# A change to a kernel

A Trainium2 kernel in raw Bass. Each change is traced through the code before it is run; then its result is given, and at the end why.

## The inputs

From the reference program:

~~~python
D_MODEL = 1024
BATCH = 1
SEQ = 128
DEPTH = 2
DEC_BATCH = 1
DEC_SEQ = 128
PAST_LEN = 128
GRID_W = 64
ROPE_BASE = 10000.0
HEAD_DIM = 64
A_HEADS = 6
A_KV_HEADS = 2
A_GROUP = A_HEADS // A_KV_HEADS
WINDOW = 128
WBLK = 128
B_HEADS = 4
NA_KH = 8
NA_KW = 16
C_HEADS = 6
C_Q_RANK = 256
C_KV_RANK = 128
C_NOPE = 64
C_ROPE = 32
C_V = 64
MIX_W = (A_HEADS + B_HEADS + C_HEADS) * HEAD_DIM
IN_WIDTHS = (A_HEADS * HEAD_DIM, A_KV_HEADS * HEAD_DIM, A_KV_HEADS * HEAD_DIM,
             B_HEADS * HEAD_DIM, B_HEADS * HEAD_DIM, B_HEADS * HEAD_DIM,
             C_Q_RANK, C_KV_RANK, C_ROPE)
IN_COLS = sum(IN_WIDTHS)
HEAD_SCALE = HEAD_DIM ** -0.5
C_SCALE = (C_NOPE + C_ROPE) ** -0.5
QBLK = 128
N_EXPERTS = 64
TOP_K = 6
MOE_GROUPS = 8
MOE_TOPK_GROUPS = 4
D_EXPERT = 256
D_SHARED = 256
ROUTED_SCALE = 2.5
MOE_BLK = 128
NEG = -1e30
EPS = 1e-6
kernel_name = "hybrid_dit_prefix_step"
~~~

## The kernel

This version passes the check below. Parts that the changes do not touch are left out, as marked.

~~~python
from contextlib import ExitStack
import numpy as np
import concourse.bass as bass
from concourse import mybir
F32 = mybir.dt.float32
BF16 = mybir.dt.bfloat16
I32 = mybir.dt.int32
ALU = mybir.AluOpType
ACT = mybir.ActivationFunctionType
AX = mybir.AxisListType
P = 128
DEPTH, D, T = 2, 1024, 128
KD = D // P
NG = 2
HD, NH = 64, 16
A_H, A_KV, B_H, C_H = 6, 2, 4, 6
A_GROUP = A_H // A_KV
CQ, CKV, CR, CN = 256, 128, 32, 64
CD = CN + CR
WIDTHS = (A_H * HD, A_KV * HD, A_KV * HD, B_H * HD, B_H * HD, B_H * HD, CQ, CKV, CR)
OFF = [sum(WIDTHS[:i]) for i in range(len(WIDTHS) + 1)]
O_QA, O_KA, O_VA, O_QB, O_KB, O_VB, O_CQ, O_CKV, O_KR, IN_COLS = OFF
NZ = IN_COLS // 4
HEAD_SCALE = HD ** -0.5
C_SCALE = CD ** -0.5
GRID_W, NA_KH, NA_KW = 64, 8, 16
ROWS = T // GRID_W
EPS = 1e-6
# ... lines 29 to 32 left out
XU = 32
# ... lines 34 to 38 left out
STEPS = len(ORDER)
# ... lines 40 to 46 left out
SLOT = 6144
NSLOT = 4
CHUNK = 2048
NCH = NSLOT * SLOT // CHUNK
# ... lines 51 to 58 left out
LOADS = chunk_loads()
LIGHT = min(u for kind, u in ORDER if kind == "Q")
PLACE = list(range(LIGHT)) + list(range(LIGHT + 2, E)) + [LIGHT, LIGHT + 1]
KEYT = 3
KH = A_KV + B_H + C_H
PAIRS = A_GROUP + B_H // 2
QSLOTS, KSLOTS = PAIRS + C_H, 1 + B_H // 2 + C_H
TURN = (0, 1, 2, 11, 3, 4, 5, 10, 6, 13, 8, 15, 7, 12, 9, 14)
# ... lines 67 to 73 stand in the diff
    t = np.arange(T)
    row, col = (t // GRID_W).astype(np.float32), (t % GRID_W).astype(np.float32)
    k = np.zeros((P, C_COLS), np.float32)
    for at, dim in ((C_ROT64, HD), (C_ROT32, CR)):
# ... lines 78 to 103 left out
def backbone(nc, I, consts, skew, rows, O):
    y_prompt, y_sample, new_ak, new_av, new_bk, new_bv, new_ckv, new_kr = O
    ctx = ExitStack()
    with ctx:
        def sb(name, shape, dt=F32):
            return ctx.enter_context(nc.sbuf_tensor(name, shape, dt))
# ... lines 110 to 121 left out
        def sem(name):
            return ctx.enter_context(nc.semaphore(name))
        ring_buf = sb("ring", [P, NSLOT * SLOT])
        ring = ring_buf[:].rearrange("p (q w) -> p q w", q=NSLOT)
        xt = sb("xt", [P, KD, NG * T])
        ht = sb("ht", [P, KD, NG * T])
        wide = sb("wide", [P, NG, D])
        z = sb("z", [P, NG, IN_COLS])
        h2 = z[:].rearrange("p t c -> p (t c)")[:, 0:NG * D].rearrange("p (t d) -> p t d", t=NG)
        tbl = sb("tbl", [P, C_COLS])
        ones = sb("ones", [P, P])
        mhalf = sb("mhalf", [P, 4])
        vec_rows = sb("vec_rows", [V_ROWS, DEPTH, P])
        colsl = sb("colsl", [P, DEPTH, V_ROWS])
        csilu = sb("csilu", [P, KD, 32])
        ada_sb = sb("ada_sb", [P, 512])
        ctanh = sb("ctanh", [P, NG, KD])
        modl = sb("modl", [P, DEPTH, 48, NG])
# ... lines 140 to 145 stand in the diff
        w_uq = sb("w_uq", [P, 2, C_H * CD])
# ... lines 147 to 154 left out
        st = sb("st", [P, 4])
# ... lines 156 to 158 left out
        heads = sb("heads", [P, 2 * CHUNK])
# ... lines 160 to 190 left out
        we = route_view([NG, E])
# ... lines 192 to 196 left out
        fin = plan_view([E], XU)
# ... lines 198 to 200 left out
        oneh = plan_view([XU], E)
# ... lines 202 to 220 left out
        ysb = moe_view([D])
# ... lines 222 to 227 stand in the diff
        ps = ctx.enter_context(nc.psum_tensor("ps", [P, 8, 512], F32))
        ident = tbl[:, C_ID:C_ID + P]
        xview = ps[:, 0:4, :].rearrange("p b (c n) -> p (b c) n", c=2)
        cache_ak, cache_av = cache[:, 0:128], cache[:, 128:256]
# ... lines 232 to 273 stand in the diff
            return (first[l + 1] * SLOT // CHUNK + n) % NCH
        def half_of(c):
            return ring_buf[:, c * CHUNK:(c + 1) * CHUNK].rearrange("p (k f) -> p k f", k=KD)
        def down_of(c):
            return ring_buf[:, c * CHUNK:(c + 1) * CHUNK].rearrange("p (k d) -> p k d", k=2)
        sh_gate_up = heads[:].rearrange("p (g k f) -> p g k f", g=2, k=KD)
# ... lines 280 to 287 stand in the diff
        def landed(l, n):
# ... lines 289 to 295 stand in the diff
        NSG = len(score_groups)
# ... lines 297 to 328 left out
        def copy_set(eng, n, on_act):
# ... lines 330 to 339 left out
            else:
                d, at = (P, i) if kind == "q" else (CD, PAIRS + i)
                scale = HEAD_SCALE if kind == "q" else C_SCALE
                m = min(2, PAIRS - i) if kind == "q" else 2
                dst = qt[0:d, at:at + m, :, :]
                src = ps[0:d, bank, 0:m * NG * T].rearrange("p (s t n) -> p s t n", s=m, t=NG)
            if on_act:
                eng.activation(dst, src, ACT.Copy, scale=scale).then_inc(S["qk_a"], 1)
            else:
# ... lines 349 to 371 stand in the diff
                        kinds = [LOADS[j][0] for j in range(len(LOADS) - NCH, len(LOADS))
                                 if chunk_of(l - 1, j) // (SLOT // CHUNK) == q]
                        for part, signal in (("gate", "gl"), ("up", "gu"), ("down", "y1")):
                            if part in kinds:
                                sp.wait_ge(S[signal], done)
                    if i >= NSLOT:
                        before = es[i - NSLOT]
                        if before[0] == "ada":
# ... lines 380 to 385 stand in the diff
                        sp.dma_start(dst[:, 0:(k1 - k0) * 2048].rearrange("p (k n) -> p k n", k=k1 - k0),
                                     I["w_ada"][al, k0 * P:k1 * P, third * 2048:(third + 1) * 2048]
# ... lines 388 to 395 stand in the diff
                        sp.dma_start(dst[:, 0:4 * D].rearrange("p (k n) -> p k n", k=4),
                                     w_out[k0 * P:(k0 + 4) * P, :].rearrange("(k p) n -> p k n", p=P)
                                     ).then_inc(s_ring[q], 16)
                def settle():
                    sp.sem_inc(s_sp, 1)
# ... lines 401 to 427 left out
                for i, (kind, u) in enumerate(ORDER):
# ... lines 429 to 445 left out
                    for part in PARTS:
                        for e in range(FEW[kind]):
                            part_b, step_b, _ = LOADS[n - NCH]
                            if (part_b, step_b) != waited:
                                sp.wait_ge(S[used_by[part_b]], steps_done(step_b))
                                settle()
                                waited = (part_b, step_b)
# ... lines 453 to 458 stand in the diff
                for dst, src in ((w_uq[:], I["c_w_uq"][l].rearrange("(k p) n -> p k n", p=P)),
                                 (w_ukv[:], I["c_w_ukv"][l]),
                                 (w_router[:], I["router_w"][l].rearrange("(k p) n -> p k n", p=P)),
                                 (rbias[:], I["router_bias"][l:l + 1, :].to_broadcast([P, E])),
                                 (kvg[:], I["c_kv_norm_g"][l:l + 1, :].to_broadcast([P, CKV])),
                                 (sink[:, 0:8].rearrange("p (j a) -> p j a", j=2)[:, :, 0:A_GROUP],
                                  I["a_sink"][l:l + 1, :].rearrange("o (j a) -> o j a", j=2)
                                  .to_broadcast([P, 2, A_GROUP])),
                                 (cache_ak, I["cache_a_k"][0, l].rearrange("t h d -> t (h d)")),
                                 (cache_av, I["cache_a_v"][0, l].rearrange("t h d -> t (h d)")),
                                 (cache_bk, I["cache_b_k"][0, l].rearrange("t h d -> t (h d)")),
                                 (cache_bv, I["cache_b_v"][0, l].rearrange("t h d -> t (h d)")),
                                 (cache_ckv, I["cache_c_kv"][0, l]),
                                 (cache_kr, I["cache_c_krope"][0, l])):
                    pool.dma_start(dst, src).then_inc(s_small, 16)
            def bias_table(l):
                for h in range(B_H):
                    for r in range(3):
# ... lines 477 to 479 left out
                        src = I["b_rpb"][l, h, rr:rr + 1, :].to_broadcast([GRID_W, RPB_C])
                        pool.dma_start(out, src).then_inc(s_skew1, 16)
            pool.memset(ones[:], 1.0).then_inc(s_set, 1)
            pool.memset(mhalf[:], -0.5).then_inc(s_set, 1)
# ... lines 484 to 500 stand in the diff
                for r in range(ROWS):
                    for c in range(ROWS):
                        rr = c - r + ROWS - 1
                        src = bass.AP(skew.tensor, skew.offset + rr * BB + NA_KW - 1,
                                      [[BW, GRID_W], [3 * BB, B_H], [1, GRID_W]])
                        pool.dma_start(bias_b[r * GRID_W:(r + 1) * GRID_W, :, c * GRID_W:(c + 1) * GRID_W],
                                       src).then_inc(s_bias, 16)
# ... lines 508 to 523 left out
                pool.tensor_tensor(rs[:], ms[:], mhalf[:, 0:NG], ALU.pow).then_inc(S["rs"], 1)
                pool.wait_ge(s_shift, 16 * (l + 1))
                pool.wait_ge(s_out, 96 * (l + 1))
                for t in range(NG):
                    pool.wait_ge(S["h2_a"], 2 * l + t + 1)
                    pool.tensor_tensor(h2[:, t, :].rearrange("p (b c a) -> p c a b", b=KD, c=KD),
                                       wide[:, t, :].rearrange("p (c a b) -> p c a b", b=KD, c=KD),
                                       shift_rows.rearrange("p (c g a b) -> p g c a b", g=NG, b=KD, c=KD)[:, t],
                                       ALU.add).then_inc(S["h2"], 1)
                if l + 1 < DEPTH:
# ... lines 534 to 556 stand in the diff
                    last = squares_of(k, b)
                if i == 3:
                    last.then_inc(S["ssq"], 1)
# ... lines 560 to 565 left out
            def spread(n, b):
# ... lines 567 to 577 stand in the diff
                for k in range(*ADA_K[part]):
                    for q in range(4):
                        o = (k - ADA_K[part][0]) * 2048 + q * 512
                        last = pe.matmul(ps[32 * q:32 * q + 32, 7, :], csilu[:, k, :], ring[:, slots[l][ent], o:o + 512],
                                         start=(k == 0), stop=(k == KD - 1))
                last.then_inc(S["ada_mm"], 1)
            def ada_turn(n):
                pe.wait_ge(S["ada_c"], n + 1)
# ... lines 586 to 605 stand in the diff
                        if k == 4:
                            pe.wait_ge(S["ht_a"], l + 1)
                        order = [(t, n) for t in range(NG) for n in range(4)] if k < KD - 1 else \
                            [(0, 3), (1, 3)] + [(t, n) for t in range(NG) for n in range(3)]
# ... lines 610 to 619 stand in the diff
                                elif n == 2:
                                    last.then_inc(S["z_mm"] if t == 0 else S["win_mm"], 1)
                    if i < NWIN - 1:
                        last.then_inc(S["win_mm"], 1)
# ... lines 624 to 967 left out
                done, xdone = again + done, again + xdone
                pe.wait_ge(S["xga"], done + (LOOP + l + 1))
                pe.wait_ge(S["xgb"], done + (LOOP + l + 1))
                for _ in gather(done + (LOOP + l + 1)):
                    pass
                for i in range(LOOP, STEPS):
# ... lines 974 to 987 stand in the diff
            def then(ins):
                own[0] += 1
                ins.then_inc(s_act, 1)
# ... lines 991 to 1010 stand in the diff
                    for g in range(NG):
                        last = act.activation(ht[:, c, g * T:(g + 1) * T], ht[:, c, g * T:(g + 1) * T], ACT.Identity,
                                              scale=gs1[:, c, g:g + 1], bias=mod[:, c, g:g + 1])
                last.then_inc(S["ht_a"], 1)
                act.wait_ge(S["zl_mm"], l + 1)
                for t in range(NG):
                    act.activation(wide[:, t, 0:CQ], ps[:, 4 * t + 3, O_CQ - 3 * NZ:O_CKV - 3 * NZ], ACT.Square,
                                   accum_out=st[:, t:t + 1])
# ... lines 1019 to 1116 left out
                act.wait_ge(S["more"], l + 1)
# ... lines 1118 to 1120 left out
                done = again + done
                copy_second(done + (LOOP + l + 1))
                with act.Fori(LOOP, STEPS - 1) as r:
# ... lines 1124 to 1133 stand in the diff
            def then(ins):
                own[0] += 1
# ... lines 1136 to 1142 stand in the diff
                dve.wait_ge(S["rs"], n)
# ... lines 1144 to 1184 stand in the diff
                                  ps[:, 6, :].rearrange("p (j q r) -> p j q r", j=4, q=4)[:, :, :, 0:NG],
                                  colsl[:, al, V_B + lo:V_B + lo + 16].rearrange("p (q j) -> p j q", q=4).unsqueeze(3)
                                  .to_broadcast([P, 4, 4, NG]), ALU.add).then_inc(S["ada_add"], 1)
            def gains(l, gs, at, gain):
                dve.scalar_tensor_tensor(gs[:], modl[:, l, at:at + KD, :], 1.0,
# ... lines 1190 to 1207 stand in the diff
                dve.wait_ge(s_small, 16 * 12 * (l + 1))
                dve.tensor_scalar(nsink[:], sink[:], -1.0, None, ALU.mult)
                def move_z(t, n):
# ... lines 1211 to 1213 left out
                    lo = O_KA if n == 0 else n * NZ
# ... lines 1215 to 1426 left out
                dve.tensor_copy(xexp[:, 0:E], ps[0:1, 7, 128:128 + E]).then_inc(S["plan"], 1)
# ... lines 1428 to 1442 left out
                    dve.tensor_copy(wu[:, :, STATIC:E], units[:, NG:2 * NG, STATIC:E]).then_inc(S["units"], 1)
# ... lines 1444 to 1457 left out
                    dve.tensor_scalar(uv[:, 2:3], uv[:, 0:1], float(SLOTS["D"]), None, ALU.mult)
# ... lines 1459 to 1469 left out
                    dve.tensor_copy(oneh[:], ps[0:E, 7, 0:XU]).then_inc(S["oneh"], 1)
# ... lines 1471 to 1479 left out
                    dve.tensor_copy(xexp[:, E:E + XU], urow[0:1, XU:2 * XU]).then_inc(S["more"], 1)
                def step(J, G, i, kind=None, u=None):
# ... lines 1482 to 1486 left out
                    dve.scalar_tensor_tensor(a1[:], th[:], 1.0, ps[:, 6, 0:DE], ALU.add, ALU.mult).then_inc(S["cval"], 1)
# ... lines 1488 to 1507 left out
                    if i == PLAN + 2:
# ... lines 1509 to 1515 stand in the diff
                        shared_act(1)
                    step(done + i, done + (i + l), i, kind, u)
# ... lines 1518 to 1520 left out
                done = again + done
# ... lines 1522 to 1531 left out
                for c in range(KD):
                    if c % 2 == 0:
                        dve.wait_ge(S["added"], 4 * l + c // 2 + 1)
                    for g in range(NG):
                        last = dve.scalar_tensor_tensor(xt[:, c, g * T:(g + 1) * T], xview[:, c, g * T:(g + 1) * T],
                                                        mod[:, 40 + c, g:g + 1], xt[:, c, g * T:(g + 1) * T],
                                                        ALU.mult, ALU.add)
# ... lines 1539 to 1553 stand in the diff
        "sh_w_gate", "sh_w_up", "sh_w_down", "final_norm_g"]
_OUTS = [(1, T, D), (1, T, D), (1, DEPTH, T, A_KV, HD), (1, DEPTH, T, A_KV, HD), (1, DEPTH, T, B_H, HD),
         (1, DEPTH, T, B_H, HD), (1, DEPTH, T, CKV), (1, DEPTH, T, CR)]
def kernel(**inputs):
# ... lines 1558 to 1566 left out
    consts = nc.dram_tensor("consts", (P, C_COLS), F32, kind="ExternalInput").ap()
    skew = nc.dram_tensor("skew", (B_H, 3, BB), F32, kind="Internal").ap()
# ... lines 1569 to 1573 left out
~~~

## The check

Each version is built for the chip and then run in the instruction-level simulator with its race detector on. The run must end, and the outputs must be finite and agree with the reference within bounds. A version can fail by a data race, a semaphore race, a deadlock, NaN or inf, wrong values, a read of memory that it has not written, or a refusal by the build. The simulator fills memory that was never written with NaN and refuses most reads of bytes that still belong to an earlier tile.

## Change 1, to the kernel above

~~~diff
--- before.py
+++ after.py
@@ -67,7 +67,7 @@
 BW = GRID_W + 2 * (NA_KW - 1)
 BB = 6144
 RPB_R, RPB_C = 2 * NA_KH - 1, 2 * NA_KW - 1
-V_B, V_N1, V_N2, V_QG, V_C, V_F, V_ROWS = 0, 48, 56, 64, 66, 82, 90
+V_C, V_B, V_N1, V_N2, V_QG, V_ROWS = 0, 16, 64, 72, 80, 82
 C_ROT64, C_ROT32, C_MASK, C_ID, C_UP = 0, 64, 96, 224, 352
 C_CUM, C_TIE, C_SLOT, C_PART, C_EVEN, C_KEY, C_CAP, C_OVER, C_PLACE, C_COLS = 480, 608, 672, 800, 801, 817, 818, 882, 886, 950
 def constants():
@@ -140,6 +140,7 @@
         gs1 = sb("gs1", [P, KD, NG])
         gs2 = sb("gs2", [P, KD, NG])
         ms = sb("ms", [P, NG])
+        parts = sb("parts", [P, NG, 4])
         rs = sb("rs", [P, NG])
         rdiag = sb("rdiag", [P, NG, T])
         shr = sb("shr", [P, NG * E])
@@ -222,6 +223,7 @@
         sht = moe_view([2, NG * T])
         shift_rows = kt_buf[:, KEYT * KH * T - NG * D:]
         x1g = kt_buf[:, 0:KD * NG * T].rearrange("p (c n) -> p c n", c=KD)
+        last_gains = heads[:, 0:D]
         row16, row1 = rdiag[0:16, 0, :], rdiag[0:1, 1, :]
         by_expert = ada_sb[0:E, 0:4 * T]
         beyond = rdiag[:].rearrange("p g n -> p (g n)")[0:E, 0:2 * T]
@@ -232,42 +234,47 @@
         cache_bk, cache_bv = cache[:, 256:512], cache[:, 512:768]
         cache_ckv, cache_kr = cache[:, 768:896], cache[:, 896:928]
         ADA_K = ((0, 3), (3, 6), (6, 8))
-        ada_early = (0, 0)
         ada_late = [[(0, 1), (0, 2), (1, 0)], [(1, 1), (1, 2)]]
-        ada_first = [1, 1 + len(ada_late[0])]
+        ada_first = [0, len(ada_late[0])]
         ada_at = [[(-1, 2, 3), (6, 7, 8)], [(-1, 2, 5)]]
         WIN_K = ((0, 2), (2, 4), (4, 6), (6, 7), (7, 8))
         NWIN = len(WIN_K)
+        SPLIT_K = ((0, 6), (6, 8))
+        opening = [("split", 0, 0), ("split", 0, 1), ("in", 0), ("in", 1), ("split", 1, 0), ("split", 1, 1),
+                   ("in", 2), ("in", 3), ("in", 4)]
+        opening_at = {("split", 0, 0): 0, ("split", 0, 1): SLOT, ("in", 0): SLOT + 2048, ("in", 1): 3 * SLOT,
+                      ("split", 1, 0): 2 * SLOT, ("split", 1, 1): 3 * SLOT + 2 * IN_COLS,
+                      ("in", 2): 0, ("in", 3): 2 * IN_COLS, ("in", 4): SLOT}
+        opened = [("opening", q) for q in range(NSLOT + 2)]
         tail = [("out", 0), ("out", 1)]
-        entries = [(early if l == 0 else []) + [("in", i) for i in range(NWIN)]
-                   + [("ada", *a, i) for a in ada_late[l] for i in range(3)] + tail
-                   for l, early in enumerate([[("ada", *ada_early, i) for i in range(3)], None])]
+        entries = [(opened if l == 0 else [("in", i) for i in range(NWIN)])
+                   + [("ada", *a, i) for a in ada_late[l] for i in range(3)] + tail for l in range(DEPTH)]
         first = [sum(len(es) for es in entries[:l]) for l in range(DEPTH + 1)]
         slots = [{e: (first[l] + i) % NSLOT for i, e in enumerate(es)} for l, es in enumerate(entries)]
         s_const = sem("s_const")
         s_x = sem("s_x")
-        s_vec = sem("s_vec")
+        s_cvec, s_vec, s_more_vec = sem("s_cvec"), sem("s_vec"), sem("s_more_vec")
         s_small = sem("s_small")
         s_skew0, s_skew1, s_bias = sem("s_skew0"), sem("s_skew1"), sem("s_bias")
-        s_zero = sem("s_zero")
         s_rows, s_shift = sem("s_rows"), sem("s_shift")
         s_ring = [sem(f"s_ring{q}") for q in range(NSLOT)]
         s_chunk = [sem(f"s_chunk{c}") for c in range(NCH)]
+        s_open = {ent: s_chunk[j] for j, ent in enumerate(opening)}
         s_xload = {part: sem(f"s_x_{part}") for part in PARTS}
         s_shared = sem("s_shared")
         s_out = sem("s_out")
         s_sp = sem("s_sp")
         s_set = sem("s_set")
-        s_dve, s_act, s_pool = sem("s_dve"), sem("s_act"), sem("s_pool")
-        names = ("xt_t", "xt_c", "vec_t", "cols_c", "ctanh", "csilu", "ada_mm", "ada_c", "ada_t", "ada_add", "win_mm", "mod", "sq", "ssq", "ms", "zl_mm", "rs", "rdiag", "rs_mm",
+        s_dve, s_act = sem("s_dve"), sem("s_act")
+        names = ("xt_t", "xt_c", "cvec_t", "vec_t", "cols_c", "ctanh", "csilu", "half_mm", "half_c", "half_t", "half_add", "first_sq", "ada_mm", "ada_c", "ada_t", "ada_add", "win_mm", "mod", "sq", "ssq", "ms", "zl_mm", "rs", "rdiag", "rs_mm",
                  "hn", "ht_d", "ht_a", "z_mm", "z_d", "z_a", "stat_d", "stat_a", "stat_r", "lat_d", "kcq_t",
                  "kcq_c", "qkv_mm", "qc_c", "v_mm", "v_c", "kn_mm", "kn_c", "rope", "qk_t", "qk_d", "qk_a", "s_mm", "nmax", "prob", "norm", "p_t", "pt_c",
                  "pv", "ot_d", "ot_a", "y_mm", "x1", "x1g", "h2_t", "h2_a", "h2", "row_t", "row_c", "shr_mm", "shr", "logit", "lg", "rtanh",
                  "mask", "pos_mm", "cnt_mm", "key", "key_mm", "ohr", "exp_t", "exp_c", "xid_mm", "unit_mm", "nb", "cum_mm", "inr",
-                 "one_t", "oneh", "ext_mm", "plan", "more", "we", "units", "sh_mm",
+                 "one_t", "oneh", "ext_mm", "plan", "more", "units", "sh_mm",
                  "sh_th", "sh_a", "sh_t", "sht_c", "sel", "sw", "ga", "gb", "xga", "xgb", "gl", "gu", "th", "a",
                  "tt", "sa", "y0", "y1", "ya", "yb", "added", "x2",
-                 "htn", "fin", "fin_t", "fin_c", "cval")
+                 "htn", "x2_t", "x2_sq", "x2g", "fin_d", "fin_a", "cval")
         S = {n: sem("s_" + n) for n in names}
         block = ctx.enter_context(nc.Block())
         def chunk_of(l, n):
@@ -280,8 +287,8 @@
         sh_down = wide[:]
         def ring_count(l, ent):
             q = slots[l][ent]
-            upto = [e for m in range(l) for e in entries[m] if slots[m][e] == q]
-            upto += [e for e in entries[l][:entries[l].index(ent) + 1] if slots[l][e] == q]
+            upto = [e for m in range(l) for e in entries[m] if slots[m][e] == q and e[0] != "opening"]
+            upto += [e for e in entries[l][:entries[l].index(ent) + 1] if slots[l][e] == q and e[0] != "opening"]
             return 16 * len(upto)
         def load_of(part, i, e):
             return LOADS.index((part, i, e))
@@ -289,7 +296,16 @@
             c = chunk_of(l, n)
             upto = [LOADS[j] for m in range(l) for j in range(len(LOADS)) if chunk_of(m, j) == c]
             upto += [LOADS[j] for j in range(n + 1) if chunk_of(l, j) == c]
-            return 16 * sum(i >= 0 for part, i, e in upto)
+            return 16 * (sum(i >= 0 for part, i, e in upto) + sum(loads_of(ent) for j, ent in enumerate(opening) if j == c))
+        def rows_of(l, i):
+            at = opening_at["in", i] if l == 0 else slots[l]["in", i] * SLOT
+            n = WIN_K[i][1] - WIN_K[i][0]
+            return ring_buf[:, at:at + n * IN_COLS].rearrange("p (k n) -> p k n", k=n)
+        def loads_of(ent):
+            return 2 if ent[0] == "split" else 1
+        def split_of(h, part):
+            at, (k0, k1) = opening_at["split", h, part], SPLIT_K[part]
+            return ring_buf[:, at:at + (k1 - k0) * 1024].rearrange("p (k s n) -> p k s n", k=k1 - k0, s=2)
         def ada_count(ent):
             return [e for es in entries for e in es if e[0] == "ada"].index(ent) + 1
         score_groups = [(0, i, 4) for i in range(0, NH, 4)] + [(1, i, 2) for i in (0, 2, 4, 6, 8, 12, 10, 14)]
@@ -349,23 +365,31 @@
                 eng.tensor_scalar(dst, src, scale, None, ALU.mult).then_inc(S["qk_d"], 1)
         @block.sync
         def _(sp):
-            sp.dma_start(tbl[:], consts).then_inc(s_const, 16)
             sp.dma_start(wide[:, 0, :], I["x_prompt"][0]).then_inc(s_x, 16)
             sp.dma_start(wide[:, 1, :], I["x_sample"][0]).then_inc(s_x, 16)
-            for l in range(DEPTH):
-                for lo, src in ((V_B, I["b_ada"][l].rearrange("(r p) -> r p", p=P)),
-                                (V_N1, I["norm1_g"][l].rearrange("(r p) -> r p", p=P)),
-                                (V_N2, I["norm2_g"][l].rearrange("(r p) -> r p", p=P)),
-                                (V_QG, I["c_q_norm_g"][l].rearrange("(r p) -> r p", p=P)),
-                                (V_C, I["c_ctx"].rearrange("(r p) -> r p", p=P)),
-                                (V_C + KD, I["c"][0].rearrange("(r p) -> r p", p=P)),
-                                (V_F, I["final_norm_g"].rearrange("(r p) -> r p", p=P))):
-                    sp.dma_start(vec_rows[lo:lo + src.shape[0], l, :], src).then_inc(s_vec, 16)
+            for ent in opening:
+                if ent == ("in", 2):
+                    sp.wait_ge(S["half_mm"], 1)
+                if ent == ("in", 4):
+                    sp.wait_ge(S["half_mm"], 2)
+                if ent[0] == "split":
+                    _, h, part = ent
+                    k0, k1 = SPLIT_K[part]
+                    for s in range(2):
+                        o = s * D + h * 512
+                        sp.dma_start(split_of(h, part)[:, :, s, :], I["w_ada"][0, k0 * P:k1 * P, o:o + 512]
+                                     .rearrange("(k p) n -> p k n", p=P)).then_inc(s_open[ent], 16)
+                else:
+                    k0, k1 = WIN_K[ent[1]]
+                    sp.dma_start(rows_of(0, ent[1]), I["w_in"][0][k0 * P:k1 * P, :].rearrange("(k p) n -> p k n", p=P)
+                                 ).then_inc(s_open[ent], 16)
             done = 0
             for l in range(DEPTH):
                 w_in, w_out = I["w_in"][l], I["w_out"][l]
                 es = entries[l]
                 for i, ent in enumerate(es):
+                    if ent[0] == "opening":
+                        continue
                     q = slots[l][ent]
                     dst = ring[:, q, :]
                     if i < NSLOT and l:
@@ -380,6 +404,13 @@
                             sp.wait_ge(S["ada_mm"], ada_count(before))
                         elif before[0] == "in":
                             sp.wait_ge(S["win_mm"], NWIN * l + before[1] + 1)
+                        elif before == ("opening", 2):
+                            sp.wait_ge(S["half_mm"], 3)
+                        elif before == ("opening", 3):
+                            sp.wait_ge(S["half_mm"], 4)
+                            sp.wait_ge(S["win_mm"], 2)
+                        else:
+                            sp.wait_ge(S["win_mm"], before[1])
                     if ent[0] == "ada":
                         _, al, third, part = ent
                         k0, k1 = ADA_K[part]
@@ -388,8 +419,7 @@
                                      .rearrange("(k p) n -> p k n", p=P)).then_inc(s_ring[q], 16)
                     elif ent[0] == "in":
                         k0, k1 = WIN_K[ent[1]]
-                        sp.dma_start(dst[:, 0:(k1 - k0) * IN_COLS].rearrange("p (k n) -> p k n", k=k1 - k0),
-                                     w_in[k0 * P:k1 * P, :].rearrange("(k p) n -> p k n", p=P)
+                        sp.dma_start(rows_of(l, ent[1]), w_in[k0 * P:k1 * P, :].rearrange("(k p) n -> p k n", p=P)
                                      ).then_inc(s_ring[q], 16)
                     elif ent[0] == "out":
                         k0 = 4 * ent[1]
@@ -453,6 +483,12 @@
                             load(part, ids[e], chunk_of(l, n), s_chunk[chunk_of(l, n)])
                             n += 1
                 done = done + STEPS
+            for h in range(2):
+                sp.wait_ge(S["fin_d"], h + 1)
+                sp.dma_start(y_prompt[0][:, h * 512:(h + 1) * 512], wide[:, 0, h * 512:(h + 1) * 512]).then_inc(s_out, 16)
+                sp.wait_ge(S["fin_a"], h + 1)
+                sp.dma_start(y_sample[0][:, h * 512:(h + 1) * 512], wide[:, 1, h * 512:(h + 1) * 512]).then_inc(s_out, 16)
+            sp.wait_ge(s_out, 16 * (6 * DEPTH + 4))
         @block.gpsimd
         def _(pool):
             def small_loads(l):
@@ -484,17 +520,26 @@
             pool.memset(csilu[:], 0.0).then_inc(s_set, 1)
             pool.memset(sink[:], NEG).then_inc(s_set, 1)
             pool.memset(xg[:], 0.0).then_inc(s_set, 1)
-            pool.wait_ge(s_set, 5)
+            pool.memset(vec_rows[V_C:V_B, 1, :], 0.0).then_inc(s_set, 1)
+            pool.wait_ge(s_set, 6)
+            pool.dma_start(vec_rows[V_N2:V_QG, 0, :], I["norm2_g"][0].rearrange("(r p) -> r p", p=P)).then_inc(s_more_vec, 16)
+            pool.dma_start(vec_rows[V_B:V_N1, 1, :], I["b_ada"][1].rearrange("(r p) -> r p", p=P)).then_inc(s_more_vec, 16)
+            pool.dma_start(vec_rows[V_N1:V_N2, 1, :], I["norm1_g"][1].rearrange("(r p) -> r p", p=P)).then_inc(s_more_vec, 16)
+            pool.dma_start(vec_rows[V_N2:V_QG, 1, :], I["norm2_g"][1].rearrange("(r p) -> r p", p=P)).then_inc(s_more_vec, 16)
+            for l in range(DEPTH):
+                pool.dma_start(vec_rows[V_QG:V_ROWS, l, :], I["c_q_norm_g"][l].rearrange("(r p) -> r p", p=P))\
+                    .then_inc(s_more_vec, 16)
             sz = B_H * 3 * BB
             pool.dma_start(bass.AP(skew.tensor, skew.offset, [[sz // P, P], [1, sz // P]]),
                            xg[:, :, :].rearrange("p a b -> p (a b)")[:, 0:sz // P]).then_inc(s_skew0, 16)
-            small_loads(0)
             for l in range(DEPTH):
                 pool.wait_ge(S["ms"], 2 * l + 1)
                 pool.tensor_tensor(rs[:], ms[:], mhalf[:, 0:NG], ALU.pow).then_inc(S["rs"], 1)
                 if l == 0:
+                    pool.wait_ge(S["half_mm"], 4)
                     pool.wait_ge(s_skew0, 16)
                     bias_table(0)
+                    small_loads(0)
                 pool.wait_ge(s_skew1, 16 * 12 * (l + 1))
                 if l:
                     pool.wait_ge(S["nmax"], NSG * l)
@@ -534,23 +579,30 @@
                     pool.wait_ge(S["key"], l + 1)
                     small_loads(l + 1)
                     bias_table(l + 1)
+            pool.wait_ge(S["sh_a"], 2 * DEPTH)
+            pool.dma_start(last_gains, I["final_norm_g"].rearrange("(o n) -> o n", o=1).to_broadcast([P, D]))\
+                .then_inc(s_more_vec, 16)
             pool.wait_ge(S["ms"], 2 * DEPTH + 1)
             pool.tensor_tensor(rs[:], ms[:], mhalf[:, 0:NG], ALU.pow).then_inc(S["rs"], 1)
-            pool.wait_ge(S["fin_c"], 2)
-            pool.dma_start(y_prompt[0], wide[:, 0, :]).then_inc(s_out, 16)
-            pool.dma_start(y_sample[0], wide[:, 1, :]).then_inc(s_out, 16)
-            pool.wait_ge(s_out, 16 * (6 * DEPTH + 2))
         @block.tensor
         def _(pe):
             pe.wait_ge(s_const, 16)
-            pe.wait_ge(s_set, 5)
+            pe.wait_ge(s_set, 6)
+            pe.wait_ge(s_cvec, 32)
+            pe.transpose(ps[:, 4, 256:256 + V_B], vec_rows[0:V_B, 0, :], ident[0:V_B, 0:V_B]).then_inc(S["cvec_t"], 1)
             pe.wait_ge(s_x, 32)
-            for c in range(KD):
-                for t in range(NG):
-                    last = pe.transpose(xview[:, c, t * T:(t + 1) * T], wide[:, t, c * P:(c + 1) * P], ident)
-            last.then_inc(S["xt_t"], 1)
+            for h in range(2):
+                for c in range(4 * h, 4 * h + 4):
+                    for t in range(NG):
+                        last = pe.transpose(xview[:, c, t * T:(t + 1) * T], wide[:, t, c * P:(c + 1) * P], ident)
+                last.then_inc(S["xt_t"], 1)
+            pe.wait_ge(s_vec, 16 * 2)
+            pe.wait_ge(s_more_vec, 16 * 6)
+            for l in range(DEPTH):
+                last = pe.transpose(ps[:, 4, l * P:l * P + V_ROWS], vec_rows[:, l, :], ident[0:V_ROWS, 0:V_ROWS])
+            last.then_inc(S["vec_t"], 1)
             def sq_before(n):
-                return (4 + KD) * ((n - 1) // 2) + (4 if n % 2 == 0 else 0)
+                return (0, 0, KD, KD + 4)[n - 1]
             def sum_squares(n, i, b):
                 pe.wait_ge(S["sq"], sq_before(n) + i + 1)
                 for k in (2 * i, 2 * i + 1):
@@ -567,11 +619,6 @@
                 pe.wait_ge(S["rdiag"], n)
                 pe.matmul(ps[:, b, 256:512], ones[:], rdiag[:].rearrange("p g n -> p (g n)"),
                           start=True, stop=True).then_inc(S["rs_mm"], 1)
-            pe.wait_ge(s_vec, 16 * 7 * DEPTH)
-            for l in range(DEPTH):
-                last = pe.transpose(ps[:, 4, l * P:l * P + V_ROWS], vec_rows[:, l, :], ident[0:V_ROWS, 0:V_ROWS])
-            last.then_inc(S["vec_t"], 1)
-            pe.wait_ge(S["csilu"], 1)
             def ada_part(l, third, part):
                 ent = ("ada", *third, part)
                 pe.wait_ge(s_ring[slots[l][ent]], ring_count(l, ent))
@@ -586,20 +633,68 @@
                 for j in range(4):
                     last = pe.transpose(ps[:, 6, j * P:(j + 1) * P], ada_sb[:, j * P:(j + 1) * P], ident)
                 last.then_inc(S["ada_t"], 1)
-            for i in range(4):
-                sum_squares(1, i, 5)
-            for part in range(3):
-                ada_part(0, ada_early, part)
-            ada_turn(0)
+            def split_part(h, part):
+                pe.wait_ge(s_open["split", h, part], 32)
+                w = split_of(h, part)
+                for k in range(*SPLIT_K[part]):
+                    for q in range(4):
+                        last = pe.matmul(ps[32 * q:32 * q + 32, 7, h * 256:(h + 1) * 256], csilu[:, k, :],
+                                         w[:, k - SPLIT_K[part][0], q // 2, (q % 2) * 256:(q % 2 + 1) * 256],
+                                         start=(k == 0), stop=(k == KD - 1))
+                last.then_inc(S["half_mm"], 1)
+            def split_turn(h):
+                pe.wait_ge(S["half_c"], h + 1)
+                for j in (2 * h, 2 * h + 1):
+                    last = pe.transpose(ps[:, 6, j * P:(j + 1) * P], ada_sb[:, j * P:(j + 1) * P], ident)
+                last.then_inc(S["half_t"], 1)
+            def in_product(l, i, k, t, n):
+                o = n * NZ
+                return pe.matmul(ps[:, 4 * t + n, 0:NZ], ht[:, k, t * T:(t + 1) * T],
+                                 rows_of(l, i)[:, k - WIN_K[i][0], o:o + NZ], start=(k == 0), stop=(k == KD - 1))
+            pe.wait_ge(S["csilu"], 1)
+            split_part(0, 0)
+            spread(1, 5)
+            split_part(0, 1)
+            split_turn(0)
+            pe.wait_ge(S["ht_d"], 1)
+            for i in range(2):
+                pe.wait_ge(s_open["in", i], 16)
+                for k in range(*WIN_K[i]):
+                    if k == 1:
+                        pe.wait_ge(S["ht_d"], 2)
+                    for n in range(4):
+                        in_product(0, i, k, 0, n)
+            split_part(1, 0)
+            split_part(1, 1)
+            pe.wait_ge(S["hn"], 1)
+            in_product(0, 0, 0, 1, 0)
+            in_product(0, 0, 1, 1, 0)
+            split_turn(1)
+            for n in range(4):
+                if n == 2:
+                    pe.wait_ge(S["half_add"], 2)
+                for i in range(2):
+                    for k in range(*WIN_K[i]):
+                        if n == 0 and i == 0:
+                            continue
+                        last = in_product(0, i, k, 1, n)
+                    if n == 3:
+                        last.then_inc(S["win_mm"], 1)
+            done = xdone = 0
             done = xdone = 0
             for l in range(DEPTH):
                 if l:
                     for i in range(4):
                         sum_squares(2 * l + 1, i, 5)
-                spread(2 * l + 1, 5)
-                pe.wait_ge(S["ht_d"], 2 * l + 1)
+                    spread(2 * l + 1, 5)
+                    pe.wait_ge(S["ht_d"], 2 * l + 1)
                 for i in range(NWIN):
-                    pe.wait_ge(s_ring[slots[l][("in", i)]], ring_count(l, ("in", i)))
+                    if l == 0 and i < 2:
+                        continue
+                    if l == 0:
+                        pe.wait_ge(s_open["in", i], 16)
+                    else:
+                        pe.wait_ge(s_ring[slots[l]["in", i]], ring_count(l, ("in", i)))
                     for k in range(*WIN_K[i]):
                         if k == 1:
                             pe.wait_ge(S["ht_d"], 2 * l + 2)
@@ -610,10 +705,7 @@
                         for t, n in order:
                             if (k, t, n) == (0, 1, 0):
                                 pe.wait_ge(S["hn"], 2 * l + 1)
-                            o = (k - WIN_K[i][0]) * IN_COLS + n * NZ
-                            last = pe.matmul(ps[:, 4 * t + n, 0:NZ], ht[:, k, t * T:(t + 1) * T],
-                                             ring[:, slots[l][("in", i)], o:o + NZ],
-                                             start=(k == 0), stop=(k == KD - 1))
+                            last = in_product(l, i, k, t, n)
                             if k == KD - 1:
                                 if (t, n) == (1, 3):
                                     last.then_inc(S["zl_mm"], 1)
@@ -974,14 +1066,12 @@
                     step(done + i, done + (i + l + 1), ORDER[i][0], i, end=(i == STEPS - 1))
                 done = done + STEPS
             for i in range(4):
-                sum_squares(2 * DEPTH + 1, i, 5)
-            spread(2 * DEPTH + 1, 5)
-            pe.wait_ge(S["fin"], 1)
-            for t in range(NG):
-                for c in range(KD):
-                    last = pe.transpose(ps[:, 2 * t + c // 4, (c % 4) * P:(c % 4 + 1) * P],
-                                        ht[:, c, t * T:(t + 1) * T], ident)
-                last.then_inc(S["fin_t"], 1)
+                pe.wait_ge(S["x2"], 4 * (DEPTH - 1) + i + 1)
+                for t in range(NG):
+                    for c in (2 * i, 2 * i + 1):
+                        last = pe.transpose(ps[:, 4 + 2 * t + c // 4, (c % 4) * P:(c % 4 + 1) * P],
+                                            xt[:, c, t * T:(t + 1) * T], ident)
+                last.then_inc(S["x2_t"], 1)
         @block.scalar
         def _(act):
             own = [0]
@@ -991,20 +1081,29 @@
                 act.wait_ge(s_act, own[0])
             def squares(stream, at):
                 for i in range(4):
-                    act.wait_ge(stream, at + i + 1 if stream is not S["xt_c"] else 2)
+                    act.wait_ge(stream, at + i + 1)
                     act.activation(wide[:].rearrange("p a b -> p (a b)")[:, i * 512:(i + 1) * 512],
                                    xt[:].rearrange("p a b -> p (a b)")[:, i * 512:(i + 1) * 512],
                                    ACT.Square).then_inc(S["sq"], 1)
-            act.wait_ge(S["xt_t"], 1)
+            act.dma_start(tbl[:], consts).then_inc(s_const, 16)
+            act.dma_start(vec_rows[V_C:V_C + KD, 0, :], I["c_ctx"].rearrange("(r p) -> r p", p=P)).then_inc(s_cvec, 16)
+            act.dma_start(vec_rows[V_C + KD:V_B, 0, :], I["c"][0].rearrange("(r p) -> r p", p=P)).then_inc(s_cvec, 16)
+            act.dma_start(vec_rows[V_B:V_N1, 0, :], I["b_ada"][0].rearrange("(r p) -> r p", p=P)).then_inc(s_vec, 16)
+            act.dma_start(vec_rows[V_N1:V_N2, 0, :], I["norm1_g"][0].rearrange("(r p) -> r p", p=P)).then_inc(s_vec, 16)
+            act.wait_ge(S["cvec_t"], 1)
+            act.activation(ctanh[:].rearrange("p a b -> p (a b)"), ps[:, 4, 256:256 + V_B], ACT.Tanh,
+                           scale=0.5).then_inc(S["ctanh"], 1)
+            act.wait_ge(s_x, 32)
+            for t in range(NG):
+                act.activation(ht[:].rearrange("p a b -> p (a b)")[:, t * D:(t + 1) * D], wide[:, t, :], ACT.Square,
+                               accum_out=st[:, t:t + 1]).then_inc(S["first_sq"], 1)
+            act.wait_ge(S["xt_t"], 2)
             act.activation(xt[:, 4:8, :], xview[:, 4:8, :], ACT.Copy).then_inc(S["xt_c"], 1)
             done = xdone = 0
             for l in range(DEPTH):
                 mod = modl[:, l]
-                squares(S["x2"] if l else S["xt_c"], 4 * (l - 1))
-                if l == 0:
-                    act.wait_ge(S["cols_c"], 1)
-                    act.activation(ctanh[:].rearrange("p a b -> p (a b)"), colsl[:, 0, V_C:V_C + 2 * KD], ACT.Tanh,
-                                   scale=0.5).then_inc(S["ctanh"], 1)
+                if l:
+                    squares(S["x2"], 4 * (l - 1))
                 act.wait_ge(S["hn"], 2 * l + 1)
                 act.wait_ge(S["mod"], 2 * l + 1)
                 for c in range(4, KD):
@@ -1124,10 +1223,18 @@
                     step(r + done, r + (done + (l + 1)))
                 step(done + (STEPS - 1), done + (STEPS + l), end=True)
                 done = done + STEPS
-            squares(S["x2"], 4 * (DEPTH - 1))
-            act.wait_ge(S["fin_t"], 2)
-            act.activation(wide[:, 1, :].rearrange("p (a b) -> p a b", a=2), ps[:, 2:4, :], ACT.Copy)\
-                .then_inc(S["fin_c"], 1)
+            for i in range(4):
+                act.wait_ge(S["x2_t"], i + 1)
+                for t in range(NG):
+                    o = (i % 2) * 256
+                    last = act.activation(ht[:, 2 * i + t, :], ps[:, 4 + 2 * t + i // 2, o:o + 256], ACT.Square,
+                                          accum_out=parts[:, t, i:i + 1])
+            last.then_inc(S["x2_sq"], 1)
+            act.wait_ge(S["rs"], 2 * DEPTH + 1)
+            for h in range(2):
+                act.wait_ge(S["x2g"], 2 * h + 2)
+                act.activation(wide[:, 1, h * 512:(h + 1) * 512], wide[:, 1, h * 512:(h + 1) * 512], ACT.Copy,
+                               scale=rs[:, 1:2]).then_inc(S["fin_a"], 1)
         @block.vector
         def _(dve):
             own = [0]
@@ -1136,7 +1243,7 @@
                 ins.then_inc(s_dve, 1)
                 dve.wait_ge(s_dve, own[0])
             def mean_square(n, b):
-                dve.wait_ge(S["ssq"], n)
+                dve.wait_ge(S["ssq"], n - 1)
                 dve.tensor_scalar(ms[:], ps[:, b, 0:4].rearrange("p (g c) -> p g c", g=NG)[:, :, 0], 1.0 / D, EPS,
                                   ALU.mult, ALU.add).then_inc(S["ms"], 1)
             def diagonals(n):
@@ -1144,41 +1251,62 @@
                 for g in range(NG):
                     last = dve.tensor_scalar(rdiag[:, g, :], ident, rs[:, g:g + 1], None, ALU.mult)
                 last.then_inc(S["rdiag"], 1)
-            def norm(n, b, gs=None, shift=None, mod=None, shaped=None):
-                dve.wait_ge(S["rs_mm"], n)
-                rsb = ps[:, b, 256:512].unsqueeze(1).to_broadcast([P, 4, NG * T])
-                def shape(chunks, signal):
-                    for c in chunks:
-                        for g in range(NG):
-                            last = dve.tensor_scalar(ht[:, c, g * T:(g + 1) * T], ht[:, c, g * T:(g + 1) * T],
-                                                     gs[:, c, g:g + 1], mod[:, shift + c, g:g + 1], ALU.mult, ALU.add)
-                    last.then_inc(signal, 1)
-                then(dve.tensor_tensor(ht[:, 0:4, :], xt[:, 0:4, :], rsb, ALU.mult))
-                if gs is gs1:
-                    shape([0], S["ht_d"])
-                dve.tensor_tensor(ht[:, 4:8, :], xt[:, 4:8, :], rsb, ALU.mult).then_inc(S["hn"], 1)
-                if gs is gs1:
-                    shape([1, 2, 3], S["ht_d"])
-                if gs is gs2:
-                    dve.wait_ge(S["hn"], n)
-                    shape(range(KD), S["htn"])
-            dve.wait_ge(S["xt_t"], 1)
-            dve.tensor_copy(xt[:, 0:4, :], xview[:, 0:4, :]).then_inc(S["xt_c"], 1)
-            dve.wait_ge(S["vec_t"], 1)
-            dve.tensor_copy(colsl[:], ps[:, 4, 0:DEPTH * P].rearrange("p (l r) -> p l r", l=DEPTH)[:, :, 0:V_ROWS])\
-                .then_inc(S["cols_c"], 1)
+            def shape(chunks, gs, shift, mod):
+                for c in chunks:
+                    for g in range(NG):
+                        last = dve.tensor_scalar(ht[:, c, g * T:(g + 1) * T], ht[:, c, g * T:(g + 1) * T],
+                                                 gs[:, c, g:g + 1], mod[:, shift + c, g:g + 1], ALU.mult, ALU.add)
+                return last
+            def normed(c0, c1, b):
+                rsb = ps[:, b, 256:512].unsqueeze(1).to_broadcast([P, c1 - c0, NG * T])
+                return dve.tensor_tensor(ht[:, c0:c1, :], xt[:, c0:c1, :], rsb, ALU.mult)
             dve.wait_ge(S["ctanh"], 1)
             dve.wait_ge(s_set, 5)
             then(dve.scalar_tensor_tensor(ctanh[:].rearrange("p a b -> p (a b)"),
                                           ctanh[:].rearrange("p a b -> p (a b)"), 1.0,
-                                          colsl[:, 0, V_C:V_C + 2 * KD], ALU.add, ALU.mult))
+                                          ps[:, 4, 256:256 + V_B], ALU.add, ALU.mult))
             dve.tensor_scalar(csilu[:, :, 0:NG].rearrange("p k g -> p g k"), ctanh[:], 0.5, None, ALU.mult)\
                 .then_inc(S["csilu"], 1)
+            dve.wait_ge(S["first_sq"], 2)
+            dve.tensor_scalar(ms[:], st[:, 0:NG], 1.0 / D, EPS, ALU.mult, ALU.add).then_inc(S["ms"], 1)
+            dve.wait_ge(S["xt_t"], 1)
+            dve.tensor_copy(xt[:, 0:4, :], xview[:, 0:4, :]).then_inc(S["xt_c"], 1)
+            diagonals(1)
+            dve.wait_ge(S["vec_t"], 1)
+            dve.tensor_copy(colsl[:], ps[:, 4, 0:DEPTH * P].rearrange("p (l r) -> p l r", l=DEPTH)[:, :, 0:V_ROWS])\
+                .then_inc(S["cols_c"], 1)
+            dve.wait_ge(S["rs_mm"], 1)
+            dve.wait_ge(S["xt_c"], 2)
+            normed(0, 4, 5)
+            normed(4, KD, 5).then_inc(S["hn"], 1)
+            def split_modulation(h):
+                dve.wait_ge(S["half_mm"], 2 * h + 2)
+                dve.tensor_copy(ada_sb[:, h * 256:(h + 1) * 256], ps[:, 7, h * 256:(h + 1) * 256]).then_inc(S["half_c"], 1)
+                dve.wait_ge(S["half_t"], h + 1)
+                for s in range(2):
+                    lo = KD * s + 4 * h
+                    last = dve.tensor_tensor(modl[:, 0, lo:lo + 4, :].rearrange("p (q j) g -> p j q g", q=2),
+                                             ps[:, 6, h * 256:(h + 1) * 256].rearrange("p (j q r) -> p j q r", j=2, q=4)
+                                             [:, :, 2 * s:2 * s + 2, 0:NG],
+                                             colsl[:, 0, V_B + lo:V_B + lo + 4].rearrange("p (q j) -> p j q", q=2)
+                                             .unsqueeze(3).to_broadcast([P, 2, 2, NG]), ALU.add)
+                last.then_inc(S["half_add"], 1)
+                dve.wait_ge(S["half_add"], h + 1)
+                c = slice(4 * h, 4 * h + 4)
+                return dve.scalar_tensor_tensor(gs1[:, c, :], modl[:, 0, KD + 4 * h:KD + 4 * h + 4, :], 1.0,
+                                                colsl[:, 0, V_N1 + 4 * h:V_N1 + 4 * h + 4].unsqueeze(2)
+                                                .to_broadcast([P, 4, NG]), ALU.add, ALU.mult)
+            dve.wait_ge(S["cols_c"], 1)
+            dve.wait_ge(S["hn"], 1)
+            then(split_modulation(0))
+            shape([0], gs1, 0, modl[:, 0]).then_inc(S["ht_d"], 1)
+            shape([1, 2, 3], gs1, 0, modl[:, 0]).then_inc(S["ht_d"], 1)
+            split_modulation(1).then_inc(S["mod"], 1)
             def ada_copy(n):
                 dve.wait_ge(S["ada_mm"], 3 * (n + 1))
                 dve.tensor_copy(ada_sb[:], ps[:, 7, :]).then_inc(S["ada_c"], 1)
             def ada_add(n):
-                al, third = ([ada_early] + ada_late[0] + ada_late[1])[n]
+                al, third = (ada_late[0] + ada_late[1])[n]
                 dve.wait_ge(S["ada_t"], n + 1)
                 lo = 16 * third
                 dve.tensor_tensor(modl[:, al, lo:lo + 16, :].rearrange("p (q j) g -> p j q g", q=4),
@@ -1190,18 +1318,20 @@
                                          colsl[:, l, gain:gain + KD].unsqueeze(2).to_broadcast([P, KD, NG]),
                                          ALU.add, ALU.mult).then_inc(S["mod"], 1)
                 dve.wait_ge(S["mod"], 2 * l + (1 if gs is gs1 else 2))
-            ada_copy(0)
-            ada_add(0)
-            dve.wait_ge(S["ada_add"], 1)
-            gains(0, gs1, 8, V_N1)
             done = xdone = 0
             for l in range(DEPTH):
                 mod, cols = modl[:, l], colsl[:, l]
                 if l:
                     gains(l, gs1, 8, V_N1)
-                mean_square(2 * l + 1, 5)
-                diagonals(2 * l + 1)
-                norm(2 * l + 1, 5, gs1, 0, mod)
+                    mean_square(2 * l + 1, 5)
+                    diagonals(2 * l + 1)
+                    dve.wait_ge(S["rs_mm"], 2 * l + 1)
+                    then(normed(0, 1, 5))
+                    shape([0], gs1, 0, mod).then_inc(S["ht_d"], 1)
+                    normed(1, 4, 5)
+                    normed(4, KD, 5).then_inc(S["hn"], 1)
+                    dve.wait_ge(S["hn"], 2 * l + 1)
+                    shape([1, 2, 3], gs1, 0, mod).then_inc(S["ht_d"], 1)
                 dve.wait_ge(S["stat_a"], l + 1)
                 dve.tensor_scalar(st[:, 0:2], st[:, 0:2], 1.0 / CQ, EPS, ALU.mult, ALU.add)
                 dve.tensor_scalar(st[:, 2:4], st[:, 2:4], 1.0 / CKV, EPS, ALU.mult, ALU.add).then_inc(S["stat_d"], 1)
@@ -1509,7 +1639,11 @@
                         slots_beyond()
                         diagonals(2 * l + 2)
                     if i == SHARED - 1:
-                        norm(2 * l + 2, 7, gs2, 24, mod)
+                        dve.wait_ge(S["rs_mm"], 2 * l + 2)
+                        normed(0, 4, 7)
+                        normed(4, KD, 7).then_inc(S["hn"], 1)
+                        dve.wait_ge(S["hn"], 2 * l + 2)
+                        shape(range(KD), gs2, 24, mod).then_inc(S["htn"], 1)
                 for i, (kind, u) in enumerate(ORDER[1:LOOP] + (("D", AGAIN),)):
                     if i == SHARED:
                         shared_act(0)
@@ -1539,15 +1673,24 @@
                     if c % 2 == 1:
                         last.then_inc(S["x2"], 1)
                 dve.wait_ge(S["x2"], 4 * l + 4)
-            mean_square(2 * DEPTH + 1, 5)
-            diagonals(2 * DEPTH + 1)
-            norm(2 * DEPTH + 1, 5)
-            dve.wait_ge(S["hn"], 2 * DEPTH + 1)
-            for c in range(KD):
-                last = dve.tensor_scalar(ht[:, c, :], ht[:, c, :], colsl[:, 0, V_F + c:V_F + c + 1], None, ALU.mult)
-            last.then_inc(S["fin"], 1)
-            dve.wait_ge(S["fin_t"], 2)
-            dve.tensor_copy(wide[:, 0, :].rearrange("p (a b) -> p a b", a=2), ps[:, 0:2, :]).then_inc(S["fin_c"], 1)
+            dve.wait_ge(s_more_vec, 16 * 7)
+            def last_gain(t, h):
+                dve.tensor_tensor(wide[:, t, h * 512:(h + 1) * 512], ps[:, 4 + 2 * t + h, :],
+                                  last_gains[:, h * 512:(h + 1) * 512], ALU.mult).then_inc(S["x2g"], 1)
+            dve.wait_ge(S["x2_t"], 2)
+            last_gain(0, 0)
+            last_gain(1, 0)
+            dve.wait_ge(S["x2_t"], 4)
+            last_gain(0, 1)
+            dve.wait_ge(S["x2_sq"], 1)
+            then(dve.tensor_reduce(ms[:], parts[:], AX.X, ALU.add))
+            dve.tensor_scalar(ms[:], ms[:], 1.0 / D, EPS, ALU.mult, ALU.add).then_inc(S["ms"], 1)
+            last_gain(1, 1)
+            dve.wait_ge(S["rs"], 2 * DEPTH + 1)
+            dve.wait_ge(S["x2g"], 4)
+            for h in range(2):
+                dve.tensor_scalar(wide[:, 0, h * 512:(h + 1) * 512], wide[:, 0, h * 512:(h + 1) * 512], rs[:, 0:1], None,
+                                  ALU.mult).then_inc(S["fin_d"], 1)
 _INS = ["x_prompt", "x_sample", "cache_a_k", "cache_a_v", "cache_b_k", "cache_b_v", "cache_c_kv", "cache_c_krope",
         "c", "c_ctx", "norm1_g", "norm2_g", "w_ada", "b_ada", "w_in", "a_sink", "b_rpb", "c_q_norm_g", "c_w_uq",
         "c_kv_norm_g", "c_w_ukv", "w_out", "router_w", "router_bias", "exp_w_gate", "exp_w_up", "exp_w_down",
~~~

### Trace

1. Hunks in order.
- `V_*` offsets reordered; `V_ROWS` 90→82, `V_F` gone.
- New `parts` [P,2,4]; `last_gains` aliases `heads[:, 0:D]`.
- `opening` entries with fixed `ring_buf` offsets; six `opened` placeholders; `s_open` reuses `s_chunk[0..8]`; new `s_cvec`, `s_more_vec`, `half_*`, `first_sq`, `x2_t`, `x2_sq`, `x2g`, `fin_d`, `fin_a`.
- `ring_count`, `landed` adjusted; `rows_of`, `split_of`.
- SP: opening loads, waits on `half_mm`/`win_mm`, final stores.
- Pool: sixth memset, vec loads, `small_loads(0)` moved, `last_gains` load.
- PE: `cvec_t` into bank 4 cols 256:272, `sq_before`, split matmuls into bank 7, early `in_product` into banks 0..7, final transposes into banks 4..7.
- ACT: const loads, Tanh from bank 4, squares with accumulators, new tail.
- DVE: `mean_square` count, `normed`/`shape`, `split_modulation`, new tail.

2. Ring layout. IN_COLS = 384+128+128+768+256+128+32 = 1824, NZ = 456. split(0,0): 0..6144. split(0,1): 6144..8192. in0: 8192..11840. split(1,0): 12288..18432. in1: 18432..22080. split(1,1): 22080..24128 ≤ 24576. in2 0..3648 and in3 3648..5472 follow `half_mm` ≥ 1; in4 6144..7968 follows `half_mm` ≥ 2. No live overlap.

3. Slot reuse. entries[0] has 6+9+2 = 17 items, as before (3+5+9+2). i=6 → slot 2, `half_mm` 3 (split(1,0) read). i=7 → slot 3, `half_mm` 4 and `win_mm` 2 (in1). i=8 → slot 0, before=("opening",4), `win_mm` 4 = in3 done. i=9 → slot 1, `win_mm` 5. `win_mm` counts: two in the opening at n=3 (i=0, i=1), then i=2→3, i=3→4, i=4→5. Consistent.

4. `s_open` counts: split entries get 2×16 = 32, `landed` adds 16×`loads_of` for j == c; NCH = 12 ≥ 9. Consistent.

5. `vec_rows` coverage. Layer 0: 0:16 (`s_cvec` 32), 16:72 (`s_vec` 32), 72:82 (Pool). Layer 1: 0:16 memset (`s_set` 6), 16:82 Pool; `s_more_vec` six loads = 96. All 82 rows are written before `vec_t`.

6. Bank 4 in the opening. Does the `vec_t` transpose (PE write, cols 0:82 and 128:210, all 128 partitions) meet a read of cols 256:272 by another engine? ACT reads `ps[:, 4, 256:256 + V_B]` after `cvec_t`, raising `ctanh`. DVE then reads the same columns in `scalar_tensor_tensor(...)`, after `ctanh`, and raises `csilu` one instruction later. PE's sequence: `cvec_t` transpose, `wait_ge(s_x, 32)`, 16 transposes into banks 0..3, `wait_ge(s_vec, 16 * 2)`, `wait_ge(s_more_vec, 16 * 6)`, then the bank 4 transposes. `pe.wait_ge(S["csilu"], 1)` stands after them. The increments of `s_vec` and `s_more_vec` come from DMAs issued before the Tanh or on Pool, which carry no order from `ctanh` or `csilu`. So the PE write and the ACT and DVE reads of bank 4 are unordered. The Trainium skill, "PSUM — Partial Sum Buffer", states that two engines on one bank and quadrant collide even at disjoint columns. In the earlier code the Tanh read `colsl` in SBUF, so this pair is new. The bytes are disjoint; the conflict is at bank level.

7. Bank 7 in the opening. `split_part(1, 0)` writes cols 256:512 with `start`. DVE read cols 0:256 before `half_c` 1, which `split_turn(0)` waited on. Closed. `in_product(t=1, n=3)` overwrites bank 7 after `half_add` 2, which follows DVE's copy for h=1 (PE waited `half_c` 2). Bank 6 (n=2) waits `half_add` 2. Closed. `split_turn(1)` writes bank 6 cols 256:512; DVE's h=0 reads precede `ht_d` 1, waited. Closed.

8. Banks 0..5. t=0 products overwrite `xview` banks 0..3 after `ht_d` 1, which follows DVE's `xt_c` 2 and `hn` 1 waits. t=1, n=0 writes bank 4 after `hn` 1; DVE waited `cols_c` 1 before `ht_d` 1. Bank 5 (n=1) after `hn` 1, the last reader of the spread. Accumulation: each bank holds one group, k=0 first with `start`; bank 4 gets k=0,1 early, skips i=0 later, then k=2,3. Correct.

9. `ht` written by ACT squares (elements 0..2048 = all of `ht`), `first_sq` 2 waited by DVE before `normed`. `st[:, 0:2]` read by DVE after `first_sq` 2; rewritten by ACT after `zl_mm`. ACT reads `wide` after `s_x` 32, alongside PE's SBUF reads. Closed.

10. Counts. `sq`: layer 0 no longer squares at n=1; n=2 gives KD=8 (issuer left out), n=3 starts at 8, n=4 at 12, matching the old formula minus 4. `ssq`: first increment at n=2, so `n - 1`. `ms`: opening 1, final 5; Pool waits 5. `mod`: 1 from `split_modulation(1)`. `hn`: 1 in the opening, ACT waits 1. `ada_first` = [0,3] matches the shortened list. PE's k==4 wait on `ht_a` survives in i=2.

11. Same-engine neighbours on DVE. Layer 1: `then(normed(0, 1, 5))`, `shape([0])`, then disjoint chunks, `hn` wait before `shape([1,2,3])`. `split_modulation` waits `half_add` before reading `modl`. `ms` in the tail uses `then`. `shape([0])` after `then(split_modulation(0))` reads chunk 0 of `gs1[0:4]`. Closed.

12. Modulation values. Quadrant q holds s = q//2, columns (q%2)×256 of half h; chunk index = 4h + 2(q%2) + j, matching `(q j)` with q=2. Shift lands in `modl[0:8]`, scale in `[8:16]`. Correct.

13. Tail banks. PE step i writes banks 4+i//2 and 6+i//2. ACT reads step i's banks after `x2_t` ≥ i+1. Run i=0: ACT reads banks 4 and 6, cols 0:256, after `x2_t` 1. PE's i=1 writes banks 4 and 6, cols 256:512, waiting only on `x2` 6. Nothing orders these: a second bank conflict. Also DVE `last_gain(0, 0)` reads bank 4 whole after `x2_t` 2, while ACT's i=1 square reads bank 4 cols 256:512 after the same count; no wait lies between them, and those bytes overlap as two reads on one bank by two engines. `last_gain(0, 1)` on bank 5 likewise precedes the `x2_sq` wait. The earlier tail gave DVE banks 0:2 and ACT banks 2:4 after `fin_t` 2, keeping banks apart.

14. Tail, remainder. `last_gains` load follows `sh_a` 4; the last PE read of `heads` relative to `sh_a` is in lines left out. `s_more_vec` 112 is the full count. ACT's h=0 waits `x2g` 2 (t=1,h=0), h=1 waits 4. `s_out` final 16×(12+4). `s_small` waits unchanged. Earlier readers of banks 4..7 before the final transposes are in lines left out.

15. Weighing. Counts, coverage and values agree; no deadlock appears, since `small_loads(0)` waits on `half_mm` 4, which needs no small load. What remains are unordered cross-engine accesses to one PSUM bank: bank 4 in the opening (step 6), met first, and banks 4..7 in the tail (step 13). All are on disjoint bytes or read against read, so they count only as bank conflicts, which the check lists as races. The forecast is a data race, first at the `vec_t` transposes against the Tanh or DVE read of bank 4.

Verdict before the run: it fails with a data race (chance of passing: 40 in 100).

### Result

The version failed with a data race.

~~~text
PsumBankConflict: PSUM bank conflict (core 0): PE WRITE(ps) and the earlier Activation READ(ps) both use PSUM bank 4, partitions 0-31, and nothing orders them: the earlier instruction is Activation instruction #6 and engine PE is only synchronized with Activation instructions through #0.
Prior Instruction I-8926 : ACT Activation wait:S[s_cvec_t]>=1 out=[dt.float32@ctanh_set:[[16, 128], [1, 16]]] in=[dt.float32@ps_set+2304:[[4096, 128], [1, 16]], 0, 0.5, 0] func=ActivationFunctionType.Tanh  update:S[s_ctanh]++1
Current Instruction I-2774 :  PE Matmult wait:S[s_more_vec]>=96 out=[dt.float32@ps_set+2048:[[4096, 128], [1, 82]]] in=[dt.float32@tbl_set+224:[[950, 82], [1, 82]], dt.float32@vec_rows_set:[[256, 82], [1, 128]]] start_tensor_calc=True stop_tensor_calc=True is_transpose=True tile_size=(128, 128) tile_position=(0, 0) 
~~~

## Trying a fix

Step 6 found it: the message's Current `Matmult` is the first `vec_t` transpose and its Prior is the Tanh, bank 4. PE must wait for `csilu`, ordered after both readers. Step 13's tail conflicts are the same slip: ACT must follow each bank's last transpose, DVE its squares.

~~~diff
--- before.py
+++ after.py
@@ -599,4 +599,5 @@
             pe.wait_ge(s_vec, 16 * 2)
             pe.wait_ge(s_more_vec, 16 * 6)
+            pe.wait_ge(S["csilu"], 1)
             for l in range(DEPTH):
                 last = pe.transpose(ps[:, 4, l * P:l * P + V_ROWS], vec_rows[:, l, :], ident[0:V_ROWS, 0:V_ROWS])
@@ -652,5 +653,4 @@
                 return pe.matmul(ps[:, 4 * t + n, 0:NZ], ht[:, k, t * T:(t + 1) * T],
                                  rows_of(l, i)[:, k - WIN_K[i][0], o:o + NZ], start=(k == 0), stop=(k == KD - 1))
-            pe.wait_ge(S["csilu"], 1)
             split_part(0, 0)
             spread(1, 5)
@@ -1225,10 +1225,10 @@
                 done = done + STEPS
             for i in range(4):
-                act.wait_ge(S["x2_t"], i + 1)
+                act.wait_ge(S["x2_t"], 2 * (i // 2) + 2)
                 for t in range(NG):
                     o = (i % 2) * 256
                     last = act.activation(ht[:, 2 * i + t, :], ps[:, 4 + 2 * t + i // 2, o:o + 256], ACT.Square,
                                           accum_out=parts[:, t, i:i + 1])
-            last.then_inc(S["x2_sq"], 1)
+                last.then_inc(S["x2_sq"], 1)
             act.wait_ge(S["rs"], 2 * DEPTH + 1)
             for h in range(2):
@@ -1678,10 +1678,9 @@
                 dve.tensor_tensor(wide[:, t, h * 512:(h + 1) * 512], ps[:, 4 + 2 * t + h, :],
                                   last_gains[:, h * 512:(h + 1) * 512], ALU.mult).then_inc(S["x2g"], 1)
-            dve.wait_ge(S["x2_t"], 2)
+            dve.wait_ge(S["x2_sq"], 2)
             last_gain(0, 0)
             last_gain(1, 0)
-            dve.wait_ge(S["x2_t"], 4)
+            dve.wait_ge(S["x2_sq"], 4)
             last_gain(0, 1)
-            dve.wait_ge(S["x2_sq"], 1)
             then(dve.tensor_reduce(ms[:], parts[:], AX.X, ALU.add))
             dve.tensor_scalar(ms[:], ms[:], 1.0 / D, EPS, ALU.mult, ALU.add).then_inc(S["ms"], 1)
~~~

`csilu` needs only `cvec_t`, the Tanh and the memsets, so the earlier wait closes bank 4 without a cycle. In the tail ACT waits for counts 2, 2, 4, 4 of `x2_t`; `x2_sq` now reaches 4, and DVE reads each pair of banks after its squares. No wait of PE depends on these counts. Readers of banks 4 to 7 and of `heads` in left-out lines remain the main risk. Chance of passing: 77 in 100.

The patched version stopped with an error in the simulator.

~~~text
RuntimeError: Attempt to update semaphore #131 s_out but it's being used by a software dma
~~~

### A second try, on top of the first

The run shows both bank repairs cleared the first fault, and another that it hid now stands: the simulator refuses an update of `s_out`, because a software DMA uses it. DMAs on the Pool queue have software-made descriptors, those on SP hardware-made ones, as the Trainium skill's "DMA: Bandwidth & Descriptors" says. The change moved the final stores from Pool to SP but kept `s_out`, whose other 6 DMAs a layer are likely issued by Pool in left-out lines. The four SP stores need a semaphore that no software DMA raises. `s_x` already has two SP loads, total 32, waited for by PE and ACT long before; four stores bring it to 96. Pool's own `s_out` wait reaches 192, all 6 * DEPTH others. Other printed DMA semaphores show no such mix.

~~~diff
--- before.py
+++ after.py
@@ -486,8 +486,8 @@
             for h in range(2):
                 sp.wait_ge(S["fin_d"], h + 1)
-                sp.dma_start(y_prompt[0][:, h * 512:(h + 1) * 512], wide[:, 0, h * 512:(h + 1) * 512]).then_inc(s_out, 16)
+                sp.dma_start(y_prompt[0][:, h * 512:(h + 1) * 512], wide[:, 0, h * 512:(h + 1) * 512]).then_inc(s_x, 16)
                 sp.wait_ge(S["fin_a"], h + 1)
-                sp.dma_start(y_sample[0][:, h * 512:(h + 1) * 512], wide[:, 1, h * 512:(h + 1) * 512]).then_inc(s_out, 16)
-            sp.wait_ge(s_out, 16 * (6 * DEPTH + 4))
+                sp.dma_start(y_sample[0][:, h * 512:(h + 1) * 512], wide[:, 1, h * 512:(h + 1) * 512]).then_inc(s_x, 16)
+            sp.wait_ge(s_x, 16 * 6)
         @block.gpsimd
         def _(pool):
~~~

SP alone raises `s_x`, so the two kinds of DMA no longer meet on one semaphore, and no semaphore is added to the pool of them. The stores follow `fin_d` and `fin_a`, hence the earlier waits for 32, so no early wait can count them. Two loads and four stores make 96. The refusal came at the final stores, so most of the run had already passed; wrong values at the comparison remain the risk. Chance of passing: 88 in 100.

The patched version passed the check.

The run confirms that both the bank conflict and the refusal over `s_out` are gone; the patched version was not run on a chip. It is a cure. It gives up overlap: ACT's squares wait for all the transposes into a bank, and DVE's products for the squares. No run reported or tested the tail conflicts alone. The second try is wrong to credit both bank repairs with clearing the first fault: only the moved wait for `csilu` answers the first message, and the waits on `x2_t` and `x2_sq` answer conflicts read from the code. That Pool issues the other `s_out` DMAs, and that the refusal came at the final stores, was inferred.

## Why change 1 failed

The rule is per bank and quadrant: the Trainium skill, "PSUM — Partial Sum Buffer", states that two engines on one bank and 32-partition quadrant collide when they access it at the same time, even at different addresses, reads against reads included. In the earlier kernel the `vec_t` transposes also wrote bank 4, but the Tanh read `colsl` in SBUF after `cols_c`.

The second fault has its own rule, which the simulator enforced: a semaphore in use by a software DMA may not be raised by another kind of update, here by SP's hardware DMAs. In the earlier kernel Pool issued the two final stores itself, so their updates of `s_out` were software DMAs too.

On a chip, overlap in time of the bank 4 accesses would raise a collision error and could corrupt the Tanh input; not run.

The trace in hindsight. Step 6 decided the first fault, and the message confirms its ACT pair. Step 3 has one slip, which does not bear on either fault: `entries[0]` now has 17 items, but the old sum 3+5+9+2 is 19, so the count is not "as before". Step 14 checked the total of `s_out` but not which engines raise it, and so missed the second fault. Step 15 is therefore wrong that only unordered accesses to PSUM banks remained. No run reported step 13's tail conflicts on banks 4 to 7; the patched version removes them with waits on `x2_t` and `x2_sq`. Steps 10 and 14 rested on left-out lines (the `sq` issuer for n=2, readers of `heads`, earlier readers of banks 4 to 7). The first result bears out step 15's reading that accesses to disjoint columns of one bank count as a race.

To carry over. When a change makes ACT or DVE read or write PSUM, list every other engine's access to that bank in the same 32-partition quadrants, whatever the columns, and find the semaphore wait that orders each pair; waits raised only by unrelated DMAs give no such order. When it moves a DMA to another engine, check that its semaphore is not shared between software and hardware DMAs.
